# A change to a kernel

A Trainium2 kernel in Tile. Each change is traced through the code before it is run; then its result is given, and at the end why.

## The inputs

From the reference program:

~~~python
D_MODEL = 2048
BATCH = 1
SEQ = 256
DEPTH = 1
N_HEADS = 16
QK_NOPE_DIM = 128
ROPE_DIM = 64
V_HEAD_DIM = 128
Q_LORA_RANK = 512
KV_LORA_RANK = 512
MLA_WIDTH = N_HEADS * V_HEAD_DIM
CONV_WIDTH = D_MODEL
CONV_K = 3
ROPE_THETA = 10000.0
RMS_EPS = 1e-6
BLOCK_Q = 128
IN_SPLIT = [
    Q_LORA_RANK,
    KV_LORA_RANK,
    ROPE_DIM,
    MLA_WIDTH,
    CONV_WIDTH,
    CONV_WIDTH,
    CONV_WIDTH,
    CONV_WIDTH,
    D_MODEL,
    D_MODEL,
]
IN_TOTAL = sum(IN_SPLIT)
kernel_name = "hybrid_mla_shortconv_gated_merge"
_drawn_inputs = setup_inputs
def setup_inputs(seed: int = 0) -> dict:
    key = jax.random.key(seed)
    ks = jax.random.split(key, 16)
    f32 = jnp.float32
    def w(k, shape, fan_in):
        return jax.random.normal(k, shape, f32) * (fan_in ** -0.5)
    def gain(k, n):
        return 1.0 + 0.02 * jax.random.normal(k, (n,), f32)
    x = jax.random.normal(ks[0], (BATCH, SEQ, D_MODEL), f32)
    start = jax.random.randint(ks[1], (BATCH, 1), 0, 1024, dtype=jnp.int32)
    positions = start + jnp.arange(SEQ, dtype=jnp.int32)[None, :]
    return {
        "x": x,
        "positions": positions,
        "pre_norm_g": gain(ks[2], D_MODEL),
        "w_in": w(ks[3], (D_MODEL, IN_TOTAL), D_MODEL),
        "q_a_norm_g": gain(ks[4], Q_LORA_RANK),
        "w_q_b": w(ks[5], (Q_LORA_RANK, N_HEADS * (QK_NOPE_DIM + ROPE_DIM)), Q_LORA_RANK),
        "kv_a_norm_g": gain(ks[6], KV_LORA_RANK),
        "w_kv_b": w(ks[7], (KV_LORA_RANK, N_HEADS * (QK_NOPE_DIM + V_HEAD_DIM)), KV_LORA_RANK),
        "conv_w": w(ks[8], (CONV_K, CONV_WIDTH), CONV_K),
        "w_o_mla": w(ks[9], (MLA_WIDTH, D_MODEL), MLA_WIDTH),
        "w_o_conv": w(ks[10], (CONV_WIDTH, D_MODEL), CONV_WIDTH),
        "w_out": w(ks[11], (D_MODEL, D_MODEL), D_MODEL),
        "post_norm_g": gain(ks[12], D_MODEL),
    }
def setup_inputs(seed=0):
    import zlib
    import numpy as np
    out = dict(_drawn_inputs(seed))
    spreads = {}
    factors = {'q_a_norm_g': 8.0, 'kv_a_norm_g': 8.0, 'post_norm_g': 4.103}
    for name, (base, spread) in spreads.items():
        noise = np.random.default_rng([zlib.crc32(name.encode()), seed]).standard_normal(out[name].shape)
        drawn = base * np.exp(spread * noise) if base else spread * noise
        out[name] = __import__('jax').numpy.asarray(drawn.astype(out[name].dtype))
    for name, factor in factors.items():
        out[name] = (out[name] * factor).astype(out[name].dtype)
    return out
~~~

## The kernel

This version passes the check below.

~~~python
import math
from contextlib import ExitStack
import numpy as np
import concourse.bass as bass
import concourse.tile as tile
from concourse import mybir
from concourse._compat import with_exitstack
from concourse.masks import make_causal_mask, make_identity
F32 = mybir.dt.float32
F32R = mybir.dt.float32r
I32 = mybir.dt.int32
AF = mybir.ActivationFunctionType
ALU = mybir.AluOpType
PSUM = bass.MemoryType.PSUM
P = 128
S = 256
NT = S // P
D = 2048
KD = D // P
H = 16
DN = 128
DR = 64
DV = 128
R = 512
KR = R // P
HG = 2
NG = H // HG
EPS = 1e-6
SCALE = 1.0 / math.sqrt(DN + DR)
MASKED = -3e38
UNIT = 2048
LINE = 32
HALF = UNIT // 2
SQ = S // 4
XW = S + R
PV = {}
_at = 0
for _name, _n in (
    ("pre_g", KD), ("q_g", KR), ("kv_g", KR),
    ("cw0", KD), ("cw1", KD), ("cw2", KD), ("freq", 1), ("sign", 1),
):
    PV[_name] = (_at, _n)
    _at += _n
PV_N = _at
def _two_pi():
    from fractions import Fraction
    return Fraction("6.28318530717958647692528676655900576839433879875021164195")
def _parts_exact(bits, n):
    from fractions import Fraction
    x = _two_pi()
    out = []
    for _ in range(n):
        e = math.frexp(float(x))[1]
        q = Fraction(2) ** (e - bits)
        c = (x / q).__floor__() * q
        out.append(float(c))
        x -= c
    return out
FINE = _parts_exact(9, 7)
COARSE = _parts_exact(16, 3)
_terms = [(2.0**29 * c, 0, c) for c in FINE] + [(2.0**14 * c, 1, c) for c in FINE]
TERMS = [(w, c) for m, w, c in sorted(_terms, reverse=True) if m > 2.0**-29]
@with_exitstack
def tile_layer(ctx: ExitStack, tc: tile.TileContext, xw, x, pos, pvec, post_g, wc, wi, wkr, wqk, wrv, wsq, out):
    nc = tc.nc
    def matmul(*a, **kw):
        return tc.keep_in_program_order(nc.tensor.matmul(*a, **kw))
    def transpose(*a):
        return tc.keep_in_program_order(nc.tensor.transpose(*a))
    const = ctx.enter_context(tc.tile_pool(name="const", bufs=1))
    top = ctx.enter_context(tc.tile_pool(name="top", bufs=1, side="right"))
    ssq = top.tile([P, NT, LINE // 2], F32, name="ssq")
    part = top.tile([P, LINE], F32, name="part")[:, :NT]
    row_s = [top.tile([P, LINE], F32, name=f"fss{t}")[:, :1] for t in range(NT)]
    row_r = [top.tile([P, LINE], F32, name=f"frr{t}")[:, :1] for t in range(NT)]
    top.tile([P, 120], F32, name="top_pad")
    wpool = ctx.enter_context(tc.tile_pool(name="wpool", bufs=1))
    psum = ctx.enter_context(tc.tile_pool(name="psum", bufs=1, space=PSUM))
    plan = []
    def add(ap, width=UNIT):
        plan.append((ap, width))
        return len(plan) - 1
    n_wi = 0
    def add_wi():
        nonlocal n_wi
        n_wi += 1
        return add(wi[n_wi - 1])
    u_qa = [add(xw[i], 2 * XW) for i in range(KD // 2)]
    u_ckv = [add(wc[k]) for k in range(4)]
    u_kr = add(wkr, HALF)
    u_head, u_grp = [[0] * 5 for _ in range(H)], [[0, 0] for _ in range(NG)]
    order = []
    for h in range(H):
        g, second = divmod(h, HG)
        if h == 0:
            order += [(h, 0), (h, 1), (0, "a"), (0, "b"), (h, 2), (h, 3), (h, 4), (1, "a")]
        else:
            order += [(h, i) for i in range(5)]
            if g + 1 < NG:
                order.insert(-1, (g + 1, "ab"[second]))
    for i, j in order:
        if j == "a":
            u_grp[i][0] = add(wqk[i])
        elif j == "b":
            u_grp[i][1] = add(wrv[i], 3 * HALF // 2)
        else:
            u_head[i][j] = add_wi()
    u_d = [[[add(wsq[n, c, k]) for k in range(4)] for n in range(4)] for c in range(4)]
    u_out = [[add(wsq[4, c, k]) for k in range(4)] for c in range(4)]
    raws, splits, early = {}, {}, {}
    done = {"raw": 0, "split": 0}
    def load_raw(i):
        ap, w = plan[i]
        t = early.get(i)
        if t is None:
            t = wpool.tile([P, UNIT], F32, name=f"raw{i}", tag="raw", bufs=3)
        cuts = {0: (S, XW, 2 * XW), 1: (0, XW, 2 * XW), 2: (0, XW, 2 * XW)}.get(i, (0, w))
        for a, b in zip(cuts[:-1], cuts[1:]):
            nc.sync.dma_start(out=t[:, a:b], in_=ap[:, a:b])
        raws[i] = t
        if i == u_ckv[1]:
            tc.keep_in_program_order(nc.sync.dma_start(out=x_tok, in_=x))
    def split_unit(i):
        t, w = raws.pop(i), plan[i][1]
        parts = []
        if i == u_kr:
            t = t[:, :w].rearrange("p (k c) -> p k c", k=KD)
            for h in range(2):
                both = wpool.tile([P, HALF], F32R, name=f"whi{i}_{h}", tag="whi", bufs=5)
                both = both[:, :].rearrange("p (k j c) -> p k j c", k=KD // 2, j=2)
                ks = slice(h * KD // 2, (h + 1) * KD // 2)
                split_act(both[:, :, 0], both[:, :, 1], t[:, ks])
                parts.append(both.rearrange("p k j c -> p k (j c)"))
            splits[i] = parts
            return
        if i <= u_qa[-1]:
            hi, lo = (wpool.tile([P, HALF], F32R, name=f"{o}{i}", tag=o, bufs=5) for o in ("whi", "wlo"))
            for j in range(2):
                k, o = 2 * i + j, j * XW
                src = x_first if k == 0 else t[:, o : o + S]
                split_scaled(x_both, src, k)
                split_act(hi[:, j * R : (j + 1) * R], lo[:, j * R : (j + 1) * R], t[:, o + S : o + XW], True)
            splits[i] = [(hi, lo)]
            return
        for h in range(0, w, HALF):
            n = min(HALF, w - h)
            if u_out[3][0] <= i < u_out[3][3]:
                hi, lo = (op.tile([P, HALF], F32R, name=f"w{o}{i}_{h}") for o in ("hi", "lo"))
            else:
                hi = wpool.tile([P, HALF], F32R, name=f"whi{i}_{h}", tag="whi", bufs=5)
                lo = wpool.tile([P, HALF], F32R, name=f"wlo{i}_{h}", tag="wlo", bufs=5)
            split_act(hi[:, :n], lo[:, :n], t[:, h : h + n])
            parts.append((hi, lo))
        splits[i] = parts
    def ahead(i, raw=3, split=1):
        while done["raw"] < min(i + raw, len(plan)):
            load_raw(done["raw"])
            done["raw"] += 1
        while done["split"] < min(i + 1 + split, len(plan)):
            while done["raw"] <= done["split"]:
                load_raw(done["raw"])
                done["raw"] += 1
            split_unit(done["split"])
            done["split"] += 1
    def take(i):
        ahead(i)
        parts = splits.pop(i)
        def piece(j, n):
            o = j * n
            h, o = o // HALF, o % HALF
            return parts[h][0][:, o : o + n], parts[h][1][:, o : o + n]
        return piece
    def bank(name, tag="mm", bufs=4):
        return psum.tile([P, 512], F32, name=name, tag=tag, bufs=bufs)
    def product(ps, a, b, first, last):
        (ah, al), (bh, bl) = a, b
        matmul(ps, ah, bh, start=first, stop=False)
        matmul(ps, ah, bl, start=False, stop=False)
        matmul(ps, al, bh, start=False, stop=last)
    def halves(blocks):
        for ps, w, both, first, _ in blocks:
            matmul(ps[:, :], w[0], both, start=first, stop=False)
        for ps, w, both, _, last in blocks:
            matmul(ps[:, :S], w[1], both[:, :S], start=False, stop=last)
    def split_act(hi, lo, src, keep=False):
        a = nc.scalar.activation(hi, src, AF.Copy)
        b = nc.vector.tensor_tensor(lo, src, hi.bitcast(F32), op=ALU.subtract)
        if keep:
            tc.keep_in_program_order(a)
            tc.keep_in_program_order(b)
    pv = const.tile([P, -(-PV_N // LINE) * LINE + S], F32, name="pv")
    nc.scalar.dma_start(out=pv[:, :], in_=pvec)
    x_first = pv[:, -(-PV_N // LINE) * LINE :]
    def col(name, k=0):
        o, _ = PV[name]
        return pv[:, o + k : o + k + 1]
    ident = const.tile([P, P], F32, name="ident")
    make_identity(nc, ident[:, :])
    ones = const.tile([P, P], F32, name="ones")
    nc.gpsimd.memset(ones[:, :], 1.0)
    mhalf = const.tile([P, 1], F32, name="mhalf")
    nc.gpsimd.memset(mhalf[:, :], -0.5)
    hpi = const.tile([P, 1], F32, name="hpi")
    nc.gpsimd.memset(hpi[:, :], math.pi / 2)
    warm = const.tile([P, 1], F32, name="warm")
    nc.scalar.activation(warm[:, :], mhalf[:, :], AF.Sigmoid)
    idle = bank("idle", tag="sm", bufs=1)
    for _ in range(9):
        matmul(idle[:, :P], ones[:, :], ones[:, :], start=True, stop=True)
    const.tile([P, LINE - 8 + 112], F32, name="const_pad")
    cos_t = const.tile([P, S], F32, name="cos_t")
    sin_t = const.tile([P, S], F32, name="sin_t")
    r_x = const.tile([P, S], F32, name="r_x")
    r_both = const.tile([P, LINE], F32, name="r_both")
    r_col, r_sq = r_both[:, :NT], r_both[:, NT : 2 * NT]
    main = ctx.enter_context(ExitStack())
    hp = main.enter_context(tc.tile_pool(name="hp", bufs=1))
    x_both = hp.tile([P, KD, 2 * S], F32R, name="x_both")
    fstack = main.enter_context(ExitStack())
    fp = fstack.enter_context(tc.tile_pool(name="fp", bufs=1, side="right"))
    at_f = fp.tile([P, H, S], F32, name="at_f")
    cv_f = fp.tile([P, KD, S], F32, name="cv_f")
    bstack = main.enter_context(ExitStack())
    bp = bstack.enter_context(tc.tile_pool(name="bp", bufs=1, side="right"))
    qa = bp.tile([P, KR, 2 * S], F32R, name="qa")
    ckv = bp.tile([P, KR, 2 * S], F32R, name="ckv")
    kr = bp.tile([P, 2, S], F32R, name="kr")
    bp.tile([P, 4 * LINE], F32, name="bp_pad")
    mask = bp.tile([P, 3 * P], F32, name="mask")
    nc.gpsimd.memset(mask[:, :], 0.0)
    for o in (0, 2 * P):
        make_causal_mask(nc, mask[:, o : o + P], mask_val=MASKED)
    lat_f = {n: at_f[:, 4 * i : 4 * i + 4, :].rearrange("p (t k) s -> p t (k s)", t=NT) for i, n in enumerate(("qa", "ckv"))}
    kr_f, kr_g = at_f[:, 8, :], at_f[:, 9, :]
    x_tok = cv_f[:, :, :].rearrange("p (t k) s -> p t (k s)", t=NT)
    n = 2 * XW // S
    for i, area in enumerate((cv_f[:, :n, :], cv_f[:, n : 2 * n, :], at_f[:, H - n :, :])):
        early[u_qa[3 + i]] = area.rearrange("p k s -> p (k s)")
    def temp(name, shape=(P, S), dt=F32, bufs=2, tag=None):
        tag, n = tag or name.rstrip("0123456789_"), shape[-1]
        if n % LINE == 0:
            return bp.tile(list(shape), dt, name=name, tag=tag, bufs=bufs)
        return bp.tile([P, -(-n // LINE) * LINE], dt, name=name, tag=tag, bufs=bufs)[:, :n]
    def split_scaled(dst, src, k):
        if k == 0:
            a = nc.vector.tensor_scalar(dst[:, k, :S], src, col("pre_g", k), None, op0=ALU.mult)
        else:
            a = nc.scalar.activation(dst[:, k, :S], src, AF.Copy, scale=col("pre_g", k))
        tc.keep_in_program_order(a)
        tc.keep_in_program_order(
            nc.vector.scalar_tensor_tensor(
                dst[:, k, S:], src, col("pre_g", k), dst[:, k, :S].bitcast(F32), op0=ALU.mult, op1=ALU.subtract
            )
        )
    def squares(name, chunks):
        ss = temp(f"ss_{name}", (P, NT), tag="rms_s")
        for t, (src, junk) in enumerate(chunks):
            a = nc.scalar.activation(junk, src, AF.Square, accum_out=ss[:, t : t + 1])
            if name == "x":
                tc.keep_in_program_order(a)
        return ss
    def inverse_root(r, v):
        tc.keep_in_program_order(
            nc.gpsimd.tensor_tensor(r, v, mhalf[:, :].to_broadcast([P, NT]), op=ALU.pow)
        )
    def input_norm():
        ss = squares("x", [(x_tok[:, t, :], x_tok[:, t, :]) for t in range(NT)])
        v = temp("v_x", (P, NT), tag="rms_v")
        nc.vector.tensor_scalar(v[:, :], ss[:, :], 1.0 / D, EPS, op0=ALU.mult, op1=ALU.add)
        inverse_root(r_col[:, :], v[:, :])
        nc.vector.tensor_tensor(r_sq[:, :], r_col[:, :], r_col[:, :], op=ALU.mult)
        dgs = []
        for t in range(NT):
            dg = temp(f"dg{t}", (P, P), tag=f"rms_d{t}", bufs=1)
            nc.vector.tensor_scalar(dg[:, :], ident[:, :], r_col[:, t : t + 1], None, op0=ALU.mult)
            dgs.append(dg)
        return dgs
    def input_rows(dgs):
        rb = bank("rb", tag="sm", bufs=1)
        for t in range(NT):
            matmul(rb[:, t * P : (t + 1) * P], ones[:, :], dgs[t][:, :], start=True, stop=True)
        nc.scalar.activation(r_x[:, :], rb[:, :S], AF.Copy)
    def whole(dst, ps):
        t = temp("half")
        nc.scalar.activation(t[:, :], ps[:, S:], AF.Copy)
        nc.vector.tensor_tensor(dst, ps[:, :S], t[:, :], op=ALU.add)
    def rows(dst):
        nc.vector.tensor_tensor(dst, dst, r_x[:, :], op=ALU.mult)
    def project(u, name, both=x_both, **kw):
        w = take(u)
        ps = bank(name, **kw)
        halves([(ps, w(k, P), both[:, k, :], k == 0, k == KD - 1) for k in range(KD)])
        return ps
    def tables():
        pi = temp("ta_i", (P, SQ), I32, 1)
        for q in range(4):
            nc.gpsimd.dma_start(
                out=pi[32 * q : 32 * q + 32, :], in_=pos[:, SQ * q : SQ * (q + 1)].to_broadcast([32, SQ])
            )
        y, n1, n2, r = (temp(f"ta_{n}", (P, SQ), bufs=1) for n in "ymnr")
        def scale(*a, **kw):
            tc.keep_in_program_order(nc.gpsimd.tensor_scalar(*a, **kw))
        def minus(*a):
            tc.keep_in_program_order(nc.gpsimd.tensor_tensor(*a, op=ALU.subtract))
        tc.keep_in_program_order(nc.gpsimd.tensor_copy(y[:, :], pi[:, :]))
        scale(r[:, :], y[:, :], col("freq"), None, op0=ALU.mult)
        def less(r, n, c):
            scale(y[:, :], n[:, :], c, None, op0=ALU.mult)
            minus(r[:, :], r[:, :], y[:, :])
        inv = 1.0 / (2.0 * math.pi)
        big, small = 1.5 * 2.0**38, 1.5 * 2.0**23
        scale(y[:, :], r[:, :], inv, None, op0=ALU.mult)
        scale(n1[:, :], y[:, :], big, big, op0=ALU.add, op1=ALU.subtract)
        minus(n2[:, :], y[:, :], n1[:, :])
        scale(n2[:, :], n2[:, :], small, small, op0=ALU.add, op1=ALU.subtract)
        for w, c in TERMS:
            less(r, (n1, n2)[w], c)
        scale(n1[:, :], r[:, :], inv, small, op0=ALU.mult, op1=ALU.add)
        scale(n1[:, :], n1[:, :], small, None, op0=ALU.subtract)
        for c in COARSE:
            less(r, n1, c)
        yield
        lim = float(np.nextafter(np.float32(math.pi), np.float32(0)))
        tc.keep_in_program_order(nc.vector.tensor_scalar(r[:, :], r[:, :], lim, -lim, op0=ALU.min, op1=ALU.max))
        nc.vector.scalar_tensor_tensor(y[:, :], r[:, :], -1.0, r[:, :], op0=ALU.mult, op1=ALU.max)
        tc.keep_in_program_order(nc.scalar.activation(n2[:, :], r[:, :], AF.Sin))
        tc.keep_in_program_order(nc.scalar.activation(n1[:, :], y[:, :], AF.Sin, bias=hpi[:, :], scale=-1.0))
        yield
        for o in range(4):
            for q in range(4):
                to, ti = slice(32 * o, 32 * o + 32), slice(32 * q, 32 * q + 32)
                for dst, src in ((cos_t, n1), (sin_t, n2)):
                    tc.keep_in_program_order(nc.gpsimd.tensor_copy(dst[to, SQ * q : SQ * (q + 1)], src[ti, :]))
        yield
        tc.keep_in_program_order(
            nc.vector.tensor_scalar(sin_t[:, :], sin_t[:, :], col("sign"), None, op0=ALU.mult)
        )
        yield
    def rope(src, dst):
        a, b = temp("rp_a", bufs=1), temp("rp_b", bufs=1)
        nc.vector.tensor_tensor(a[:, :], src, cos_t[:, :], op=ALU.mult)
        for q in range(4):
            i, o = slice(32 * q, 32 * q + 32), slice(32 * (q ^ 1), 32 * (q ^ 1) + 32)
            nc.vector.tensor_tensor(b[o, :], src[i, :], sin_t[i, :], op=ALU.mult)
        nc.vector.tensor_tensor(dst, a[:, :], b[:, :], op=ALU.add)
    def latent_products(pss, k, w, wk):
        cols = [x_both[:, k, o : o + P] for o in (0, P, S, S + P)]
        wh, wl_ = w(wk, R)
        for i, ws, first, last in ((0, wh, True, False), (2, wh, False, False), (0, wl_, False, True)):
            for t in range(NT):
                matmul(
                    pss[t][:, :], cols[i + t], ws, start=first and k == 0, stop=last and k == KD - 1
                )
    def latent_norm(name, pss):
        f = lat_f[name]
        ss = squares(name, [(pss[t][:, :], f[:, t, :]) for t in range(NT)])
        v, r = temp(f"v_{name}", (P, NT), tag="rms_v"), temp(f"r_{name}", (P, NT), tag="rms_r")
        nc.vector.scalar_tensor_tensor(v[:, :], ss[:, :], 1.0 / R, r_sq[:, :], op0=ALU.mult, op1=ALU.mult)
        nc.vector.tensor_scalar(v[:, :], v[:, :], EPS, None, op0=ALU.add)
        inverse_root(r[:, :], v[:, :])
        nc.vector.tensor_tensor(r[:, :], r[:, :], r_col[:, :], op=ALU.mult)
        for t in range(NT):
            nc.scalar.activation(f[:, t, :], pss[t][:, :], AF.Copy, scale=r[:, t : t + 1])
    def latent_turn(name, both, g, tags):
        f = lat_f[name]
        for j2 in range(2):
            ps = bank(f"lt_{name}{j2}", tag=tags[j2], bufs=1)
            for j in range(2):
                for t in range(NT):
                    o, b = j * S + t * P, 2 * j2 + j
                    transpose(ps[:, o : o + P], f[:, t, b * P : (b + 1) * P], ident[:, :])
            for j in range(2):
                b, src = 2 * j2 + j, ps[:, j * S : (j + 1) * S]
                nc.scalar.activation(both[:, b, :S], src, AF.Copy, scale=col(g, b))
                nc.vector.scalar_tensor_tensor(
                    both[:, b, S:], src, col(g, b), both[:, b, :S].bitcast(F32), op0=ALU.mult, op1=ALU.subtract
                )
    table_parts = tables()
    next(table_parts)
    ps_q = [bank(f"qa{t}") for t in range(NT)]
    for i in range(KD // 2):
        ahead(u_qa[i], raw=3 + len(early), split=0)
        w = take(u_qa[i])
        for j in range(2):
            latent_products(ps_q, 2 * i + j, w, j)
    ps_c = [bank(f"ckv{t}") for t in range(NT)]
    for i in range(4):
        w = take(u_ckv[i])
        for k4 in range(4):
            latent_products(ps_c, 4 * i + k4, w, k4)
        if i == 0:
            next(table_parts)
        if i == 1:
            dg = input_norm()
            latent_norm("qa", ps_q)
            next(table_parts)
    ahead(u_kr)
    w = splits.pop(u_kr)
    ps = bank("kr")
    for k in range(KD):
        matmul(ps[:, :], w[k // 8][:, k % 8], x_both[:, k, :], start=k == 0, stop=k == KD - 1)
    input_rows(dg)
    latent_norm("ckv", ps_c)
    whole(kr_f, ps)
    nc.vector.tensor_copy(kr_g[:DR, :], kr_f[DR:, :])
    nc.vector.tensor_copy(kr_g[DR:, :], kr_f[:DR, :])
    nc.vector.tensor_tensor(kr_f, kr_f, kr_g, op=ALU.add)
    def key_rope():
        rows(kr_f)
        rope(kr_f, kr_f)
        split_act(kr[:, 0, :], kr[:, 1, :], kr_f)
    def pair(name, shape, bufs=1):
        return [temp(f"{name}_{n}", shape, F32R, bufs, tag=f"{name}_{n}") for n in ("hi", "lo")]
    groups = {}
    def narrow(name, w, j, src):
        ps = bank(name)
        halves([(ps, w(j * KR + k, P), src[:, k, :], k == 0, k == KR - 1) for k in range(KR)])
        f = temp("f")
        whole(f[:, :], ps)
        return f
    def into(dst, n, f):
        split_act(dst[0][:, n, :], dst[1][:, n, :], f[:, :])
    def group_a(g):
        qn, kn = pair("qn", (P, HG, S), 2), temp("kn", (P, 2, HG, S), F32R)
        w = take(u_grp[g][0])
        for j in range(HG):
            into(qn, j, narrow(f"qn{g}_{j}", w, j, qa))
        for j in range(HG):
            into((kn[:, 0], kn[:, 1]), j, narrow(f"kn{g}_{j}", w, HG + j, ckv))
        groups[g] = [qn, kn]
    def group_b(g):
        qr, vv = temp("qr", (P, HG, S), F32R), pair("vv", (P, NT, HG * DV), 2)
        w = take(u_grp[g][1])
        f = narrow(f"qr{g}", w, 0, qa)
        rope(f[:, :], f[:, :])
        for j in range(HG):
            own, other = (slice(DR * i, DR * i + DR) for i in (j, 1 - j))
            split_act(qr[own, j, :], qr[other, j, :], f[own, :])
        for t in range(NT):
            ps = bank(f"vv{g}_{t}")
            for k in range(KR):
                c = [ckv[:, k, o + t * P : o + (t + 1) * P] for o in (0, S)]
                product(ps[:, :S], c, w(2 + k, HG * DV), k == 0, k == KR - 1)
            split_act(vv[0][:, t, :], vv[1][:, t, :], ps[:, :S])
        groups[g] += [qr, vv]
    def scores(h):
        qn, kn, qr, _ = groups[h // HG]
        j = h % HG
        sc = bank(f"sc{h}", tag="sc", bufs=1)
        t0, t1 = slice(0, P), slice(P, S)
        mm = matmul
        o = sc[:, :S].rearrange("p (i k) -> p i k", i=2)
        mm(o, qn[0][:, j, t0], kn[:, :, j, :P], start=True, stop=False)
        mm(sc[:, :P], qn[1][:, j, t0], kn[:, 0, j, :P], start=False, stop=False)
        mm(o, qr[:, j, t0], kr[:, :, :P], start=False, stop=True)
        o = sc[:, S:]
        product(o, [a[:, j, t1] for a in qn], [kn[:, i, j, :] for i in range(2)], True, False)
        for i in range(2):
            mm(o, qr[:, j, t1], kr[:, i, :], start=False, stop=i == 1)
        if h == 0:
            temp("pad", (P, 3 * LINE), bufs=1)
        p = temp("p", (P, 3 * P), bufs=1)
        half = temp("sc_half", (P, P), bufs=1)
        nc.scalar.activation(half[:, :], sc[:, P:S], AF.Copy)
        nc.vector.tensor_tensor(p[:, :P], sc[:, :P], half[:, :], op=ALU.add)
        nc.vector.tensor_tensor(p[:, :P], p[:, :P], mask[:, :P], op=ALU.add)
        nc.vector.tensor_tensor(p[:, P:], sc[:, S:], mask[:, P:], op=ALU.add)
        mx, sm, rs = temp("mx", (P, NT)), temp("sm", (P, NT)), temp("rs", (P, NT))
        nb = temp("nb", (P, NT))
        for t in range(NT):
            o = slice(t * P, (2 * t + 1) * P)
            nc.vector.reduce_max(mx[:, t : t + 1], p[:, o], axis=mybir.AxisListType.X)
        nc.vector.tensor_scalar(nb[:, :], mx[:, :], -SCALE, None, op0=ALU.mult)
        for t in range(NT):
            o = slice(t * P, (2 * t + 1) * P)
            nc.scalar.activation(
                p[:, o], p[:, o], AF.Exp, bias=nb[:, t : t + 1], scale=SCALE,
                accum_out=sm[:, t : t + 1],
            )
        nc.vector.reciprocal(rs[:, :], sm[:, :])
        for t in range(NT):
            o = slice(t * P, (2 * t + 1) * P)
            nc.vector.tensor_scalar(p[:, o], p[:, o], rs[:, t : t + 1], None, op0=ALU.mult)
        return p
    def turn(h, p):
        tp = bank(f"tp{h}", tag="tp", bufs=1)
        for b in range(3):
            transpose(tp[:, b * P : (b + 1) * P], p[:, b * P : (b + 1) * P], ident[:, :])
        pt = temp("pt", (P, 2, 3 * P), F32R, 1)
        split_act(pt[:, 0, :], pt[:, 1, :], tp[:, : 3 * P])
        return pt
    def values(h, pt, sz):
        vv = groups[h // HG][3]
        j = h % HG
        o = bank(f"o{h}", tag="o", bufs=1)
        vs = slice(j * DV, (j + 1) * DV)
        both = o[:, :].rearrange("p (i q) -> p i q", i=2)
        mm = matmul
        mm(both, vv[0][:, 0, vs], pt[:, :, :S], start=True, stop=False)
        mm(o[:, :S], vv[1][:, 0, vs], pt[:, 0, :S], start=False, stop=False)
        mm(o[:, P:S], vv[1][:, 1, vs], pt[:, 0, S:], start=False, stop=False)
        mm(both[:, :, P:], vv[0][:, 1, vs], pt[:, :, S:], start=False, stop=True)
        whole(at_f[:, h, :], o)
        nc.vector.tensor_tensor(at_f[:, h, :], at_f[:, h, :], sz[:, :], op=ALU.mult)
    def silu(name, ps):
        f, s = temp("sl_f", bufs=1), temp(name, bufs=2 if name == "sz" else 1)
        whole(f[:, :], ps)
        rows(f[:, :])
        nc.scalar.activation(s[:, :], f[:, :], AF.Sigmoid)
        nc.vector.tensor_tensor(s[:, :], f[:, :], s[:, :], op=ALU.mult)
        return s
    def values_next(h):
        g, second = divmod(h, HG)
        if g + 1 < NG:
            (group_b if second else group_a)(g + 1)
    for h in range(H):
        uz, ug, ui, ub, uc = u_head[h]
        sz = silu("sz", project(uz, f"z{h}"))
        if h == 0:
            latent_turn("qa", qa, "q_g", ("tp", "o"))
            latent_turn("ckv", ckv, "kv_g", ("sm", "sc"))
            next(table_parts)
            key_rope()
        else:
            if h == 1:
                values(0, pt, sz0)
            p = scores(h)
        cg = temp("cg", bufs=1)
        whole(cg[:, :], project(ug, f"cg{h}"))
        rows(cg[:, :])
        if h == 0:
            group_a(0)
            group_b(0)
        u = temp("u", (P, S + 2), bufs=1)
        nc.gpsimd.memset(u[:, :2], 0.0)
        whole(u[:, 2:], project(ui, f"ci{h}"))
        nc.vector.tensor_tensor(u[:, 2:], u[:, 2:], cg[:, :], op=ALU.mult)
        rows(u[:, 2:])
        if h > 0:
            pt = turn(h, p)
        c = temp("c", bufs=1)
        nc.scalar.activation(c[:, :], u[:, :S], AF.Copy, scale=col("cw0", h))
        for i in (1, 2):
            nc.vector.scalar_tensor_tensor(
                c[:, :], u[:, i : i + S], col(f"cw{i}", h), c[:, :], op0=ALU.mult, op1=ALU.add
            )
        b = temp("b", bufs=1)
        whole(b[:, :], project(ub, f"b{h}"))
        nc.vector.tensor_tensor(c[:, :], b[:, :], c[:, :], op=ALU.mult)
        rows(c[:, :])
        if h > 0:
            values(h, pt, sz)
            values_next(h)
        else:
            p = scores(h)
        sg = silu("sg", project(uc, f"c{h}"))
        nc.vector.tensor_tensor(cv_f[:, h, :], c[:, :], sg[:, :], op=ALU.mult)
        if h == 0:
            values_next(h)
            pt, sz0 = turn(h, p), sz
    bstack.close()
    cp = main.enter_context(tc.tile_pool(name="cp", bufs=1))
    at_both = cp.tile([P, H, 2 * S], F32R, name="at_both")
    cv_both = cp.tile([P, KD, 2 * S], F32R, name="cv_both")
    dp = main.enter_context(tc.tile_pool(name="dp", bufs=1))
    def split_branch(both, f, i):
        for h in (4 * i, 4 * i + 2):
            hs = slice(h, h + 2)
            split_act(both[:, hs, :S], both[:, hs, S:], f[:, hs, :], True)
    def tokens(c, n, cols):
        pss = [bank(f"sq{c}_{n}_{t}") for t in range(NT)]
        for kk in range(4):
            w = take(u_d[c][n][kk])
            if c == 0 and n < 2:
                split_branch(*((at_both, at_f), (cv_both, cv_f))[n], kk)
            for t in range(NT):
                for k4 in range(4):
                    k = 4 * kk + k4
                    a = [cols[:, k, o + t * P : o + (t + 1) * P] for o in (0, S)]
                    product(pss[t][:, :], a, w(k4, 512), k == 0, k == KD - 1)
        return pss
    def wide(name, t, bufs=1):
        return dp.tile([P, 512], F32, name=f"{name}{t}", tag=f"{name}{t}", bufs=bufs)
    def features(c, m, m_both):
        for t in range(NT):
            tp = bank(f"mt{c}_{t}", tag=("tp", "o")[t], bufs=1)
            for j in range(4):
                transpose(tp[:, j * P : (j + 1) * P], m[t][:, j * P : (j + 1) * P], ident[:, :])
            ks, ts = slice(4 * c, 4 * c + 4), slice(t * P, (t + 1) * P)
            lo = slice(t * P + S, (t + 1) * P + S)
            split_act(m_both[:, ks, ts], m_both[:, ks, lo], tp[:, :].rearrange("p (k q) -> p k q", k=4))
    waiting = m_both = None
    for c in range(4):
        gates = []
        for n in range(2):
            pss = tokens(c, n, x_both)
            if c == 0 and n == 1:
                fstack.close()
                merged_pool = ctx.enter_context(tc.tile_pool(name="merged_pool", bufs=1, side="right"))
                m_both = merged_pool.tile([P, KD, 2 * S], F32R, name="m_both")
            if waiting is not None:
                features(c - 1, waiting, m_both)
                waiting = None
            sg = []
            for t in range(NT):
                g = wide(f"sg{n}_", t)
                nc.scalar.activation(g[:, :], pss[t][:, :], AF.Sigmoid, scale=r_col[:, t : t + 1])
                sg.append(g)
            gates.append(sg)
        m = gates[0]
        pss = tokens(c, 2, at_both)
        for t in range(NT):
            nc.vector.tensor_tensor(m[t][:, :], pss[t][:, :], m[t][:, :], op=ALU.mult)
        pss = tokens(c, 3, cv_both)
        for t in range(NT):
            y = gates[1][t]
            nc.vector.tensor_tensor(y[:, :], pss[t][:, :], y[:, :], op=ALU.mult)
            nc.vector.tensor_tensor(m[t][:, :], m[t][:, :], y[:, :], op=ALU.add)
        waiting = m
    def out_product(ps, t, w, kk):
        ts = slice(t * P, (t + 1) * P)
        for k4 in range(4):
            k = 4 * kk + k4
            product(ps[:, :], (m_both[:, k, ts], m_both[:, k, t * P + S : (t + 1) * P + S]), w(k4, 512), k == 0, k == KD - 1)
    def out_products(pss, w, kk):
        for t in range(NT):
            out_product(pss[t], t, w, kk)
    pss = [bank(f"out0_{t}") for t in range(NT)]
    out_products(pss, take(u_out[0][0]), 0)
    features(3, waiting, m_both)
    main.close()
    op = ctx.enter_context(tc.tile_pool(name="op", bufs=1))
    xr = op.tile([P, NT, D], F32, name="xr")
    og = op.tile([P, NT, D], F32, name="og")
    gb = op.tile([P, D], F32, name="gb")
    nc.scalar.dma_start(out=gb[:, :], in_=post_g.to_broadcast([P, D]))
    nc.scalar.dma_start(out=xr[:, :, :], in_=x)
    def out_block(c, t, ps):
        cs = slice(512 * c, 512 * c + 512)
        junk = op.tile([P, 512], F32, name=f"junk{c}_{t}", tag="junk", bufs=2)
        nc.scalar.activation(junk[:, :], ps[:, :], AF.Square, accum_out=ssq[:, t, c : c + 1])
        if c == 3:
            rr = row_norm(t)
        nc.vector.tensor_tensor(og[:, t, cs], ps[:, :], gb[:, cs], op=ALU.mult)
        return rr if c == 3 else None
    last = []
    def row_norm(t):
        ss, rr = row_s[t], row_r[t]
        nc.vector.scalar_tensor_tensor(
            ss[:, :], ssq[:, t, 3:4], 1.0 / D, part[:, t : t + 1], op0=ALU.mult, op1=ALU.add
        )
        nc.gpsimd.tensor_tensor(rr[:, :], ss[:, :], mhalf[:, :], op=ALU.pow)
        return rr
    def finish(t, rr):
        for a, b in ((0, 256), (256, 512), (512, 1024), (1024, 1536), (1536, 2048)):
            cs = slice(a, b)
            nc.vector.scalar_tensor_tensor(
                og[:, t, cs], og[:, t, cs], rr[:, 0:1], xr[:, t, cs], op0=ALU.mult, op1=ALU.add
            )
            nc.sync.dma_start(out=out[t * P : (t + 1) * P, cs], in_=og[:, t, cs])
    for c in range(3):
        if c:
            pss = [bank(f"out{c}_{t}") for t in range(NT)]
        for kk in range(0 if c else 1, 4):
            out_products(pss, take(u_out[c][kk]), kk)
        for t in range(NT):
            out_block(c, t, pss[t])
    nc.vector.reduce_sum(part[:, :], ssq[:, :, :3], axis=mybir.AxisListType.X)
    nc.vector.tensor_scalar(part[:, :], part[:, :], 1.0 / D, EPS, op0=ALU.mult, op1=ALU.add)
    pss = [bank(f"out3_{t}") for t in range(NT)]
    for t in range(NT):
        for kk in range(4):
            if t == 0:
                last.append(take(u_out[3][kk]))
            out_product(pss[t], t, last[kk], kk)
        finish(t, out_block(3, t, pss[t]))
def _cols(w):
    k, n = w.shape
    return np.ascontiguousarray(
        w.reshape(k // P, P, n // P, P).transpose(2, 1, 0, 3)
    ).reshape(n // P, P, k)
def _feat(v):
    return v.reshape(-1, P).T
def kernel(x, positions, pre_norm_g, w_in, q_a_norm_g, w_q_b, kv_a_norm_g, w_kv_b,
           conv_w, w_o_mla, w_o_conv, w_out, post_norm_g):
    import concourse.bacc as bacc
    from concourse.bass_utils import run_bass_kernel_spmd
    arr = lambda a: np.asarray(a)
    x, w_in, w_q_b, w_kv_b = arr(x), arr(w_in), arr(w_q_b), arr(w_kv_b)
    conv_w, w_o_mla, w_o_conv, w_out = arr(conv_w), arr(w_o_mla), arr(w_o_conv), arr(w_out)
    x2 = x.reshape(S, D)
    sizes = [R, R, DR, D, D, D, D, D, D, D]
    cuts = np.cumsum([0] + sizes)
    q_a, c_kv, k_r, z, c_in, b_g, c_g, z_c, g_m, g_c = (
        w_in[:, a:b] for a, b in zip(cuts[:-1], cuts[1:])
    )
    heads = np.stack([_cols(z), _cols(c_g), _cols(c_in), _cols(b_g), _cols(z_c)], axis=1)
    wi = heads.reshape(-1, P, D)
    wq = w_q_b.reshape(R, H, DN + DR)
    wkv = w_kv_b.reshape(R, H, DN + DV)
    def grouped(w):
        w = _cols(np.ascontiguousarray(w).reshape(R, -1)).reshape(NG, -1, P, R)
        return np.ascontiguousarray(w.transpose(0, 2, 1, 3)).reshape(NG, P, -1)
    wv = np.ascontiguousarray(wkv[:, :, DN:]).reshape(KR, P, NG, HG * DV)
    wv = np.ascontiguousarray(wv.transpose(2, 1, 0, 3)).reshape(NG, P, -1)
    wqk = np.concatenate([grouped(wq[:, :, :DN]), grouped(wkv[:, :, :DN])], axis=2)
    wrv = np.concatenate([grouped(wq[:, :, DN:]), wv], axis=2)
    freq = (10000.0 ** (-np.arange(0, DR, 2) / DR)).astype(np.float32)
    pv = np.zeros((P, PV_N), np.float32)
    cols = {
        "pre_g": _feat(arr(pre_norm_g)), "q_g": _feat(arr(q_a_norm_g)), "kv_g": _feat(arr(kv_a_norm_g)),
        "cw0": _feat(conv_w[0]), "cw1": _feat(conv_w[1]), "cw2": _feat(conv_w[2]),
        "freq": np.tile(freq, 4)[:, None],
        "sign": np.repeat(np.array([1, -1, 1, -1], np.float32), 32)[:, None],
    }
    for name, (o, n) in PV.items():
        pv[:, o : o + n] = cols[name]
    xt = x2.T.reshape(KD, P, S)
    arrays = {
        "xw": np.concatenate([xt, q_a.reshape(KD, P, R)], axis=2).reshape(
            KD // 2, 2, P, XW
        ).transpose(0, 2, 1, 3).reshape(KD // 2, P, 2 * XW),
        "x": np.ascontiguousarray(x2.reshape(NT, P, D).transpose(1, 0, 2)),
        "pos": arr(positions).reshape(1, S),
        "pvec": np.concatenate([pv, np.zeros((P, -PV_N % LINE), np.float32), xt[0]], axis=1),
        "post_g": arr(post_norm_g).reshape(1, D),
        "wc": c_kv.reshape(4, 4, P, R).transpose(0, 2, 1, 3).reshape(4, P, UNIT),
        "wi": wi,
        "wkr": np.ascontiguousarray(k_r.reshape(KD, P, DR).transpose(1, 0, 2)).reshape(P, KD * DR),
        "wqk": np.ascontiguousarray(wqk),
        "wrv": np.ascontiguousarray(wrv),
        "wsq": np.stack([
            w.reshape(4, 4, P, 4, 512).transpose(3, 0, 2, 1, 4).reshape(4, 4, P, UNIT)
            for w in (g_m, g_c, w_o_mla, w_o_conv, w_out)
        ]),
    }
    nc = bacc.Bacc("TRN2", target_bir_lowering=False, num_devices=1)
    ins, args = {}, []
    for name, a in arrays.items():
        ins[f"{name}_dram"] = a
        args.append(
            nc.dram_tensor(f"{name}_dram", a.shape, mybir.dt.from_np(a.dtype), kind="ExternalInput").ap()
        )
    args.append(nc.dram_tensor("out_dram", (S, D), F32, kind="ExternalOutput").ap())
    with tile.TileContext(nc, schedule_with_timeline_sim=True) as tc:
        tile_layer(tc, *args)
    r = run_bass_kernel_spmd(nc, [ins], core_ids=[0])
    return r.results[0]["out_dram"].reshape(1, S, D)
~~~

## The check

Each version is built for the chip and then run in the instruction-level simulator with its race detector on. The run must end, and the outputs must be finite and agree with the reference within bounds. A version can fail by a data race, a semaphore race, a deadlock, NaN or inf, wrong values, a read of memory that it has not written, or a refusal by the build. The simulator fills memory that was never written with NaN and refuses most reads of bytes that still belong to an earlier tile. Tile gives a tile its slot at its first write; tiles of one tag take their slots in the order in which the code first writes them, while other ready work may be reordered; a deadlock over slots is found when the kernel is built.

## Change 1, to the kernel above

~~~diff
--- before.py
+++ after.py
@@ -37,7 +37,7 @@
 _at = 0
 for _name, _n in (
     ("pre_g", KD), ("q_g", KR), ("kv_g", KR),
-    ("cw0", KD), ("cw1", KD), ("cw2", KD), ("freq", 1), ("sign", 1),
+    ("freq", 1), ("sign", 1),
 ):
     PV[_name] = (_at, _n)
     _at += _n
@@ -61,7 +61,7 @@
 _terms = [(2.0**29 * c, 0, c) for c in FINE] + [(2.0**14 * c, 1, c) for c in FINE]
 TERMS = [(w, c) for m, w, c in sorted(_terms, reverse=True) if m > 2.0**-29]
 @with_exitstack
-def tile_layer(ctx: ExitStack, tc: tile.TileContext, xw, x, pos, pvec, post_g, wc, wi, wkr, wqk, wrv, wsq, out):
+def tile_layer(ctx: ExitStack, tc: tile.TileContext, xw, x, pos, pvec, post_g, wc, wz, wcv, wkr, wqk, wrv, cwr, wsq, out):
     nc = tc.nc
     def matmul(*a, **kw):
         return tc.keep_in_program_order(nc.tensor.matmul(*a, **kw))
@@ -80,11 +80,6 @@
     def add(ap, width=UNIT):
         plan.append((ap, width))
         return len(plan) - 1
-    n_wi = 0
-    def add_wi():
-        nonlocal n_wi
-        n_wi += 1
-        return add(wi[n_wi - 1])
     u_qa = [add(xw[i], 2 * XW) for i in range(KD // 2)]
     u_ckv = [add(wc[k]) for k in range(4)]
     u_kr = add(wkr, HALF)
@@ -104,7 +99,7 @@
         elif j == "b":
             u_grp[i][1] = add(wrv[i], 3 * HALF // 2)
         else:
-            u_head[i][j] = add_wi()
+            u_head[i][j] = add(wcv[i, j - 1] if j else wz[i])
     u_d = [[[add(wsq[n, c, k]) for k in range(4)] for n in range(4)] for c in range(4)]
     u_out = [[add(wsq[4, c, k]) for k in range(4)] for c in range(4)]
     raws, splits, early = {}, {}, {}
@@ -204,7 +199,7 @@
     nc.gpsimd.memset(hpi[:, :], math.pi / 2)
     warm = const.tile([P, 1], F32, name="warm")
     nc.scalar.activation(warm[:, :], mhalf[:, :], AF.Sigmoid)
-    idle = bank("idle", tag="sm", bufs=1)
+    idle = bank("idle", tag="st", bufs=1)
     for _ in range(9):
         matmul(idle[:, :P], ones[:, :], ones[:, :], start=True, stop=True)
     const.tile([P, LINE - 8 + 112], F32, name="const_pad")
@@ -276,7 +271,7 @@
             dgs.append(dg)
         return dgs
     def input_rows(dgs):
-        rb = bank("rb", tag="sm", bufs=1)
+        rb = bank("rb", tag="st", bufs=1)
         for t in range(NT):
             matmul(rb[:, t * P : (t + 1) * P], ones[:, :], dgs[t][:, :], start=True, stop=True)
         nc.scalar.activation(r_x[:, :], rb[:, :S], AF.Copy)
@@ -364,7 +359,7 @@
     def latent_turn(name, both, g, tags):
         f = lat_f[name]
         for j2 in range(2):
-            ps = bank(f"lt_{name}{j2}", tag=tags[j2], bufs=1)
+            ps = bank(f"lt_{name}{j2}", tag=tags[j2][0], bufs=tags[j2][1])
             for j in range(2):
                 for t in range(NT):
                     o, b = j * S + t * P, 2 * j2 + j
@@ -429,7 +424,7 @@
             into((kn[:, 0], kn[:, 1]), j, narrow(f"kn{g}_{j}", w, HG + j, ckv))
         groups[g] = [qn, kn]
     def group_b(g):
-        qr, vv = temp("qr", (P, HG, S), F32R), pair("vv", (P, NT, HG * DV), 2)
+        qr, vv = temp("qr", (P, HG, S), F32R, 1), pair("vv", (P, NT, HG * DV))
         w = take(u_grp[g][1])
         f = narrow(f"qr{g}", w, 0, qa)
         rope(f[:, :], f[:, :])
@@ -446,7 +441,7 @@
     def scores(h):
         qn, kn, qr, _ = groups[h // HG]
         j = h % HG
-        sc = bank(f"sc{h}", tag="sc", bufs=1)
+        sc = bank(f"sc{h}", tag="st", bufs=1)
         t0, t1 = slice(0, P), slice(P, S)
         mm = matmul
         o = sc[:, :S].rearrange("p (i k) -> p i k", i=2)
@@ -483,7 +478,7 @@
             nc.vector.tensor_scalar(p[:, o], p[:, o], rs[:, t : t + 1], None, op0=ALU.mult)
         return p
     def turn(h, p):
-        tp = bank(f"tp{h}", tag="tp", bufs=1)
+        tp = bank(f"tp{h}", tag="st", bufs=1)
         for b in range(3):
             transpose(tp[:, b * P : (b + 1) * P], p[:, b * P : (b + 1) * P], ident[:, :])
         pt = temp("pt", (P, 2, 3 * P), F32R, 1)
@@ -503,7 +498,7 @@
         whole(at_f[:, h, :], o)
         nc.vector.tensor_tensor(at_f[:, h, :], at_f[:, h, :], sz[:, :], op=ALU.mult)
     def silu(name, ps):
-        f, s = temp("sl_f", bufs=1), temp(name, bufs=2 if name == "sz" else 1)
+        f, s = temp("sl_f", bufs=1), temp(name)
         whole(f[:, :], ps)
         rows(f[:, :])
         nc.scalar.activation(s[:, :], f[:, :], AF.Sigmoid)
@@ -513,48 +508,77 @@
         g, second = divmod(h, HG)
         if g + 1 < NG:
             (group_b if second else group_a)(g + 1)
+    cv_t = cv_f[:, :, :].rearrange("p (j t k) s -> p j t (k s)", j=4, t=NT)
+    cv_ps = {}
+    def channels(h, i):
+        if i == 0:
+            cv_ps["now"] = [bank(f"cv{h}_{t}", tag="cv", bufs=2) for t in range(NT)]
+        w = take(u_head[h][1 + i])
+        for t in range(NT):
+            for k4 in range(4):
+                k = 4 * i + k4
+                a = [x_both[:, k, o + t * P : o + (t + 1) * P] for o in (0, S)]
+                product(cv_ps["now"][t][:, :], a, w(k4, 512), k == 0, k == KD - 1)
+        if i == 3:
+            channels_done(*divmod(h, 4))
+    def channels_done(j, n):
+        for t in range(NT):
+            ps, r = cv_ps["now"][t], r_col[:, t : t + 1]
+            w, u = cv_w[:, t, :], cv_t[:, j, t, :]
+            if n == 0:
+                nc.scalar.activation(w, ps[:, :], AF.Sigmoid, scale=r)
+            if n == 2:
+                nc.scalar.activation(u, ps[:, :], AF.Copy, scale=r)
+            else:
+                dst = u if n == 3 else w
+                nc.vector.scalar_tensor_tensor(dst, ps[:, :], r, dst, op0=ALU.mult, op1=ALU.mult)
+        if n < 3:
+            return
+        for t in (1, 0):
+            u, y = cv_t[:, j, t, :], cv_t[:, j, t, :]
+            moved = {}
+            for d in (1, 2):
+                m = temp(f"mv{d}", (P, 512), bufs=1)
+                if t:
+                    nc.gpsimd.dma_start(out=m[:d, :], in_=cv_t[P - d :, j, 0, :])
+                else:
+                    nc.gpsimd.memset(m[:d, :], 0.0)
+                nc.gpsimd.dma_start(out=m[d:, :], in_=u[: P - d, :])
+                moved[d] = m
+            for d in (0, 1, 2):
+                cw = temp("cw", (P, 512), bufs=2)
+                nc.gpsimd.dma_start(out=cw[:, :], in_=cwr[2 - d : 3 - d, 512 * j : 512 * (j + 1)].to_broadcast([P, 512]))
+                a = moved[d][:, :] if d else u
+                nc.vector.tensor_tensor(a, a, cw[:, :], op=ALU.mult)
+                if d:
+                    nc.vector.tensor_tensor(y, y, a, op=ALU.add)
+            nc.vector.tensor_tensor(y, y, cv_w[:, t, :], op=ALU.mult)
+    cv_w = bp.tile([P, NT, 512], F32, name="cv_w")
     for h in range(H):
-        uz, ug, ui, ub, uc = u_head[h]
-        sz = silu("sz", project(uz, f"z{h}"))
+        sz = silu("sz", project(u_head[h][0], f"z{h}"))
         if h == 0:
-            latent_turn("qa", qa, "q_g", ("tp", "o"))
-            latent_turn("ckv", ckv, "kv_g", ("sm", "sc"))
+            latent_turn("qa", qa, "q_g", (("st", 1), ("o", 1)))
+            latent_turn("ckv", ckv, "kv_g", (("cv", 2), ("cv", 2)))
             next(table_parts)
             key_rope()
         else:
             if h == 1:
                 values(0, pt, sz0)
             p = scores(h)
-        cg = temp("cg", bufs=1)
-        whole(cg[:, :], project(ug, f"cg{h}"))
-        rows(cg[:, :])
+        channels(h, 0)
         if h == 0:
             group_a(0)
             group_b(0)
-        u = temp("u", (P, S + 2), bufs=1)
-        nc.gpsimd.memset(u[:, :2], 0.0)
-        whole(u[:, 2:], project(ui, f"ci{h}"))
-        nc.vector.tensor_tensor(u[:, 2:], u[:, 2:], cg[:, :], op=ALU.mult)
-        rows(u[:, 2:])
+        channels(h, 1)
         if h > 0:
             pt = turn(h, p)
-        c = temp("c", bufs=1)
-        nc.scalar.activation(c[:, :], u[:, :S], AF.Copy, scale=col("cw0", h))
-        for i in (1, 2):
-            nc.vector.scalar_tensor_tensor(
-                c[:, :], u[:, i : i + S], col(f"cw{i}", h), c[:, :], op0=ALU.mult, op1=ALU.add
-            )
-        b = temp("b", bufs=1)
-        whole(b[:, :], project(ub, f"b{h}"))
-        nc.vector.tensor_tensor(c[:, :], b[:, :], c[:, :], op=ALU.mult)
-        rows(c[:, :])
+        channels(h, 2)
         if h > 0:
             values(h, pt, sz)
             values_next(h)
         else:
             p = scores(h)
-        sg = silu("sg", project(uc, f"c{h}"))
-        nc.vector.tensor_tensor(cv_f[:, h, :], c[:, :], sg[:, :], op=ALU.mult)
+        channels(h, 3)
         if h == 0:
             values_next(h)
             pt, sz0 = turn(h, p), sz
@@ -563,16 +587,28 @@
     at_both = cp.tile([P, H, 2 * S], F32R, name="at_both")
     cv_both = cp.tile([P, KD, 2 * S], F32R, name="cv_both")
     dp = main.enter_context(tc.tile_pool(name="dp", bufs=1))
-    def split_branch(both, f, i):
+    def split_branch(i):
         for h in (4 * i, 4 * i + 2):
             hs = slice(h, h + 2)
-            split_act(both[:, hs, :S], both[:, hs, S:], f[:, hs, :], True)
+            split_act(at_both[:, hs, :S], at_both[:, hs, S:], at_f[:, hs, :], True)
+    def turn_branch(i):
+        j, t = divmod(i, NT)
+        turned(f"ct{i}", cv_t[:, j, t, :], cv_both, j, t)
+    def turned(name, src, both, c, t):
+        tp = bank(name, tag=("st", "o")[t], bufs=1)
+        for j in range(4):
+            transpose(tp[:, j * P : (j + 1) * P], src[:, j * P : (j + 1) * P], ident[:, :])
+        ks, ts = slice(4 * c, 4 * c + 4), slice(t * P, (t + 1) * P)
+        lo = slice(t * P + S, (t + 1) * P + S)
+        split_act(both[:, ks, ts], both[:, ks, lo], tp[:, :].rearrange("p (k q) -> p k q", k=4))
     def tokens(c, n, cols):
         pss = [bank(f"sq{c}_{n}_{t}") for t in range(NT)]
         for kk in range(4):
             w = take(u_d[c][n][kk])
-            if c == 0 and n < 2:
-                split_branch(*((at_both, at_f), (cv_both, cv_f))[n], kk)
+            if c == 0 and n == 0:
+                split_branch(kk)
+            if c == 0 and n in (1, 2):
+                turn_branch(4 * (n - 1) + kk)
             for t in range(NT):
                 for k4 in range(4):
                     k = 4 * kk + k4
@@ -583,21 +619,12 @@
         return dp.tile([P, 512], F32, name=f"{name}{t}", tag=f"{name}{t}", bufs=bufs)
     def features(c, m, m_both):
         for t in range(NT):
-            tp = bank(f"mt{c}_{t}", tag=("tp", "o")[t], bufs=1)
-            for j in range(4):
-                transpose(tp[:, j * P : (j + 1) * P], m[t][:, j * P : (j + 1) * P], ident[:, :])
-            ks, ts = slice(4 * c, 4 * c + 4), slice(t * P, (t + 1) * P)
-            lo = slice(t * P + S, (t + 1) * P + S)
-            split_act(m_both[:, ks, ts], m_both[:, ks, lo], tp[:, :].rearrange("p (k q) -> p k q", k=4))
+            turned(f"mt{c}_{t}", m[t], m_both, c, t)
     waiting = m_both = None
     for c in range(4):
         gates = []
         for n in range(2):
             pss = tokens(c, n, x_both)
-            if c == 0 and n == 1:
-                fstack.close()
-                merged_pool = ctx.enter_context(tc.tile_pool(name="merged_pool", bufs=1, side="right"))
-                m_both = merged_pool.tile([P, KD, 2 * S], F32R, name="m_both")
             if waiting is not None:
                 features(c - 1, waiting, m_both)
                 waiting = None
@@ -609,6 +636,10 @@
             gates.append(sg)
         m = gates[0]
         pss = tokens(c, 2, at_both)
+        if c == 0:
+            fstack.close()
+            merged_pool = ctx.enter_context(tc.tile_pool(name="merged_pool", bufs=1, side="right"))
+            m_both = merged_pool.tile([P, KD, 2 * S], F32R, name="m_both")
         for t in range(NT):
             nc.vector.tensor_tensor(m[t][:, :], pss[t][:, :], m[t][:, :], op=ALU.mult)
         pss = tokens(c, 3, cv_both)
@@ -694,8 +725,6 @@
     q_a, c_kv, k_r, z, c_in, b_g, c_g, z_c, g_m, g_c = (
         w_in[:, a:b] for a, b in zip(cuts[:-1], cuts[1:])
     )
-    heads = np.stack([_cols(z), _cols(c_g), _cols(c_in), _cols(b_g), _cols(z_c)], axis=1)
-    wi = heads.reshape(-1, P, D)
     wq = w_q_b.reshape(R, H, DN + DR)
     wkv = w_kv_b.reshape(R, H, DN + DV)
     def grouped(w):
@@ -709,7 +738,6 @@
     pv = np.zeros((P, PV_N), np.float32)
     cols = {
         "pre_g": _feat(arr(pre_norm_g)), "q_g": _feat(arr(q_a_norm_g)), "kv_g": _feat(arr(kv_a_norm_g)),
-        "cw0": _feat(conv_w[0]), "cw1": _feat(conv_w[1]), "cw2": _feat(conv_w[2]),
         "freq": np.tile(freq, 4)[:, None],
         "sign": np.repeat(np.array([1, -1, 1, -1], np.float32), 32)[:, None],
     }
@@ -725,10 +753,15 @@
         "pvec": np.concatenate([pv, np.zeros((P, -PV_N % LINE), np.float32), xt[0]], axis=1),
         "post_g": arr(post_norm_g).reshape(1, D),
         "wc": c_kv.reshape(4, 4, P, R).transpose(0, 2, 1, 3).reshape(4, P, UNIT),
-        "wi": wi,
+        "wz": _cols(z),
+        "wcv": np.stack([
+            w.reshape(4, 4, P, 4, 512).transpose(3, 0, 2, 1, 4).reshape(4, 4, P, UNIT)
+            for w in (z_c, b_g, c_g, c_in)
+        ], axis=1).reshape(H, 4, P, UNIT),
         "wkr": np.ascontiguousarray(k_r.reshape(KD, P, DR).transpose(1, 0, 2)).reshape(P, KD * DR),
         "wqk": np.ascontiguousarray(wqk),
         "wrv": np.ascontiguousarray(wrv),
+        "cwr": np.ascontiguousarray(conv_w),
         "wsq": np.stack([
             w.reshape(4, 4, P, 4, 512).transpose(3, 0, 2, 1, 4).reshape(4, 4, P, UNIT)
             for w in (g_m, g_c, w_o_mla, w_o_conv, w_out)
~~~

### Trace

1. The diff, in order.
- PV loses cw0..cw2. PV_N goes from 74 to 26, so pv is 32+256 columns wide.
- `wi` is replaced by `wz` and `wcv`, and `cwr` is added. u_head[i][j] takes `wcv[i, j - 1]` or `wz[i]`.
- PSUM tags "sm", "sc" and "tp" become "st" (1 buffer). "cv" (2 buffers) is new.
- qr has 1 buffer and the vv pair has 1 buffer each. `silu` uses `temp(name)`, which gives 2 buffers.
- New are cv_t (a view of cv_f), `channels`, `channels_done`, cv_w, and temps mv1, mv2 and cw. The temps cg, u, c, b and sg go.
- The head loop calls channels(h, 0..3).
- `split_branch` covers attention only. `turn_branch`/`turned` transpose cv_t into cv_both.
- fstack closes after tokens(0, 2) instead of after n == 1.
- The host side builds wz, wcv and cwr.

2. PV. Are any removed columns still read? `col("cw0", h)` and `col(f"cw{i}", h)` left with the old loop. The remaining names are pre_g, q_g, kv_g, freq and sign, all filled in `cols`. The host pads by -26 % 32 = 6, giving 32 columns plus xt[0], the same width as the tile. Consistent.

3. Plan order. For h = 0 it is (0,0), (0,1), a0, b0, (0,2), (0,3), (0,4), a1. The code takes u_head[0][0], channels(0,0) takes index 1, then group_a(0), group_b(0), channels(0,1), channels(0,2), channels(0,3), group_a(1). These agree. For h = 1 the plan is 0, 1, 2, 3, b1, 4. The code calls `values_next` between channels(1,2) and channels(1,3), which also agrees. For h = 15 no group follows.

4. Weights. Each w goes to [c, kk, p, k4*512]. Stacking z_c, b_g, c_g, c_in on axis 1 and reshaping to 16 gives index 4c+n. `divmod(h, 4)` yields j = c and n. channels(h, i) uses k = 4i + k4 with `w(k4, 512)`; a UNIT holds 4 pieces of 512, two per HALF. Correct.

5. PSUM. mm 4 + st 1 + o 1 + cv 2 = 8 banks. The cv pair is held from channels(h,0) to channels(h,3), and nothing else requests "cv" in between. The ckv latent turn uses both before channels(0,0) and is evacuated by `latent_turn`. Can st cycle? idle, rb, the qa turn, sc0, tp0, sc1, tp1 follow one another; each is drained to SBUF (`half`, p, pt) with no read after the next one's first write. Each accumulation starts at k == 0 in its own bank, so its start flag clears no other group's bits.

6. Single buffers. vv of group 0 is last read by values(1), traced before `values_next(1)` calls group_b(1). qr of group 0 is last read by scores(1), which is also earlier. No cycle. kn keeps 2 buffers.

7. Arithmetic of `channels_done`. n=0: w = sigmoid(r*z), then w = z*r*w, which is silu. n=1: w *= b*r. n=2: u = c*r. n=3: u = cin*r*u. r_col is per token, and tokens are the partitions here. The taps are d=0 with cwr row 2, d=1 with row 1, d=2 with row 0, matching u[:, 2:], u[:, 1:] and u[:, :S] of the old form. The pass t=1 goes first, so `cv_t[P - d :, j, 0, :]` is still unconvolved. The values are right if the code can run. The vector `scalar_tensor_tensor` has one PSUM tensor input; the DMAs touch SBUF and DRAM only.

8. Slots of the new temps. `temp` computes `tag, n = tag or name.rstrip("0123456789_"), shape[-1]`. The call is `m = temp(f"mv{d}", (P, 512), bufs=1)` with no tag. For d=1, "mv1" strips to "mv"; for d=2, "mv2" strips to "mv". 512 % 32 == 0, so both are bp tiles with tag "mv" and bufs=1. They share one slot. Is the first dead before the second is first written?

9. Running h=3, j=0, t=1:
- mv1[:1] is written by DMA from cv_t[127:, 0, 0], and mv1[1:] by DMA from u[:127].
- mv2[:2] is written by DMA from cv_t[126:, 0, 0]. This is mv2's first write, so it needs the "mv" slot and must wait for mv1's release.
- mv2[2:] is written by DMA from u[:126].
- After both: `nc.vector.tensor_tensor(a, a, cw[:, :], op=ALU.mult)` on u (d=0), then the same on mv1 and `tensor_tensor(y, y, a)` reading mv1 (d=1), then mv2.
mv1's release depends on all its accessors, including the y += mv1 add.

10. Could reordering free mv1 early? mv1 * cw may run by itself. The add y += mv1 needs y, which is u, after the d=0 multiply has overwritten it in place. That multiply is a write after the read of u by the DMA `out=m[d:, :], in_=u[: P - d, :]` with m = mv2, traced earlier, so it waits for that DMA. That DMA needs mv2's slot, hence mv1's release, hence the add. The cycle is mv2 slot → add on mv1 → d=0 multiply of u → DMA into mv2. No engine order or priority breaks it.

11. Does a second cycle sit in "cw"? It has 2 buffers. The third cw waits for one of the first two, each read only by the multiply by its row, which needs no later cw, so cw is not a cause itself.

12. Would the build refuse for space before scheduling reaches this? In bp, removed: cg, c, b and sg at 1024 B each, u 288*4 = 1152 B, vv 4096 B, qr 2048 B, total 11392 B. Added: cv_w 4096, mv 2048, cw 2*2048 = 4096, total 10240 B. bp shrinks by 1152 B and pv by 256 B. The space peak there is no larger than before.

13. Later stage. turn_branch covers i = 0..7 over n = 1, 2, all before tokens(0,3) reads cv_both, and fstack closes after the last read of cv_t. m_both is created before features(0) at c = 1. at_both is fully split at n = 0. Merged_pool takes the room fp leaves, as before. No earlier fault arises.

14. Weighing. Operands, indices, banks and values close. The two shifted copies are both live yet share one slot under the stripped tag "mv", and the dependency cycle of step 10 is met on every schedule at h = 3. The forecast is a slot deadlock reported when the kernel is built.

Verdict before the run: it deadlocks (chance of passing: 3 in 100).

### Result

The version deadlocked.

~~~text
DeadlockException: Deadlock detected!
Tile mv2_2038 (needed by I-2039, InstDMACopy from kernel.py::543) is waiting for a slot of tag 'mv' of pool 'bp' (bufs=1); all of that tag's slots are held by mv1_2035.
Tile cw_2059 (needed by I-2060, InstDMACopy from kernel.py::550) is waiting for a slot of tag 'cw' (without tag= or offset=, a tile's tag is its name) of pool 'bp' (bufs=2); all of that tag's slots are held by cw_2041, cw_2048.
Tile whi48_1024_2500 (needed by I-2502, InstActivation from kernel.py::181) is waiting for a slot of tag 'whi' of pool 'wpool' (bufs=5); all of that tag's slots are held by whi46_0_2382, whi46_1024_2386, whi47_0_2462, whi47_1024_2466, whi48_0_2496.
Tile cv5_0_2458 (needed by I-2470, InstMatmult from kernel.py::67) is waiting for a slot of tag 'cv' of pool 'psum' (bufs=2); all of that tag's slots are held by cv4_0_2149, cv4_1_2150.
Tile raw51_2581 (needed by I-2582, InstDMACopy from kernel.py::114) is waiting for a slot of tag 'raw' of pool 'wpool' (bufs=3); all of that tag's slots are held by raw48_2460, raw49_2494, raw50_2535.
If the tiles on a line above must be live at the same time, raise bufs= for their tag or give some of them another tag.
  line 778, in kernel: with tile.TileContext(nc, schedule_with_timeline_sim=True) as tc:
~~~

## Trying a fix

Step 10 found this cycle: mv2_2038 waits for the one "mv" slot, held by mv1_2035. The cw_2059 line, held by cw_2041 and cw_2048, follows from it. The repair needs separate mv slots; cw gives up 2048 B for the second one.

~~~diff
--- before.py
+++ after.py
@@ -539,5 +539,5 @@
             moved = {}
             for d in (1, 2):
-                m = temp(f"mv{d}", (P, 512), bufs=1)
+                m = temp(f"mv{d}", (P, 512), bufs=1, tag=f"mv{d}")
                 if t:
                     nc.gpsimd.dma_start(out=m[:d, :], in_=cv_t[P - d :, j, 0, :])
@@ -547,5 +547,5 @@
                 moved[d] = m
             for d in (0, 1, 2):
-                cw = temp("cw", (P, 512), bufs=2)
+                cw = temp("cw", (P, 512), bufs=1)
                 nc.gpsimd.dma_start(out=cw[:, :], in_=cwr[2 - d : 3 - d, 512 * j : 512 * (j + 1)].to_broadcast([P, 512]))
                 a = moved[d][:, :] if d else u
~~~

With tags "mv1" and "mv2" both copies leave u before its in-place multiply, so the cycle is gone. The single cw slot is safe: each row has one reader, the multiply by that row, which needs no later row. The bp total stays as in the failing version, 1152 B below the passing kernel. The main risk is a fault in the new DMA shifts or later transposes that the deadlock hid. Chance of passing: 85 in 100.

The patched version passed the check.

The run confirms that separate tags cure the build's deadlock and that the values hold in the simulator; the patched version was not run on a chip. It does not test the two hunks apart. The `cw` hunk adds order that the cycle does not call for: the next tap row's load can no longer overlap the multiply by the current one.

## Why change 1 failed

The deciding rule is the slot rule stated with the check: a tile gets its slot at its first write, so with one buffer it waits for the release of the earlier tile of its tag. That `temp` strips trailing digits comes from the code. Before the change no copies were needed: with channels on the partitions, the taps read `u[:, i : i + S]` at column offsets and wrote into a separate tile `c`.

On a chip. The build stops while the instructions are being ordered, so no program exists and nothing reaches a chip.

The trace in hindsight. Steps 8 to 10 decided it. Step 5 says of a list beginning with idle that "each is drained to SBUF (`half`, p, pt)"; idle has no reader, rb goes to r_x, and the qa turn goes to qa. Its conclusion about the st tag stands. Its last sentence, "Each accumulation starts at k == 0 in its own bank", fits the cv banks but not every bank: `scores` opens two groups with a start flag in one st bank, which is harmless because the first group's matmuls all come before the second's start. The counts in steps 1, 5 and 12 hold: PV_N 74 to 26, eight PSUM banks, 11392 B removed against 10240 B added. Step 10's remark that the mv1 multiply "may run by itself" stays open, since cw_2048 is still listed as held. The patched version's pass supports the value, space and PSUM steps. The trace named no second fault, and the run showed none.

To carry over. When a change creates tiles through a helper that derives the tag from the name, compute each tag as the helper does. If two such tiles share a tag, check whether the last use of the first must wait for a write of the second; if it must, the two need separate slots. An in-place update of their common source, placed between the copies and their uses, creates such a wait if the last use of the first also needs the updated source.
